# A change to a kernel

A Trainium2 kernel in raw Bass. Each change is traced through the code before it is run; then its result is given, and at the end why.

## The inputs

From the reference program:

~~~python
D_MODEL = 1024
BATCH = 1
SEQ = 1024
DEPTH = 2
DEC_BATCH = 1
DEC_SEQ = 64
PAST_LEN = 512
CHUNK = 64
HEAD_DIM = 64
N_EVEN = (DEPTH + 1) // 2
N_ODD = DEPTH // 2
EPS = 1e-6
ROPE_THETA = 10000.0
A_HEADS = 8
A_KV_HEADS = 2
IDX_HEADS = 8
IDX_DIM = 64
IDX_W_SCALE = (IDX_HEADS * IDX_DIM) ** -0.5
TOPK_MAX = 256
QBLOCK = 128
B_HEADS = 8
B_LEFT_CHUNKS = 8
B_WINDOW = B_LEFT_CHUNKS * CHUNK
B_MAX_REL = 128
C_HEADS = 16
C_KV_HEADS = 2
C_WINDOW = 128
C_LEFT_CHUNKS = C_WINDOW // CHUNK
D_FF = -(-8 * D_MODEL // (3 * 256)) * 256
EVEN_SIZES = (A_HEADS * HEAD_DIM, A_KV_HEADS * HEAD_DIM, A_KV_HEADS * HEAD_DIM,
              IDX_HEADS * IDX_DIM, IDX_DIM, IDX_HEADS,
              B_HEADS * HEAD_DIM, B_HEADS * HEAD_DIM, B_HEADS * HEAD_DIM)
EVEN_IN = (A_HEADS + 2 * A_KV_HEADS + 3 * B_HEADS) * HEAD_DIM + (IDX_HEADS + 1) * IDX_DIM + IDX_HEADS
EVEN_OUT = (A_HEADS + B_HEADS) * HEAD_DIM
ODD_IN = (C_HEADS + 2 * C_KV_HEADS) * HEAD_DIM
~~~

The reference program's inputs, by name, type and shape:

~~~text
x_prompt: float32 [1, 1024, 1024]
x_sample: float32 [1, 64, 1024]
cache_a_k: float32 [1, 1, 512, 2, 64]
cache_a_v: float32 [1, 1, 512, 2, 64]
cache_a_kidx: float32 [1, 1, 512, 64]
cache_b_k: float32 [1, 1, 512, 8, 64]
cache_b_v: float32 [1, 1, 512, 8, 64]
cache_c_k: float32 [1, 1, 128, 2, 64]
cache_c_v: float32 [1, 1, 128, 2, 64]
norm_mix: float32 [2, 1024]
norm_ffn: float32 [2, 1024]
w_in_even: float32 [1, 1024, 2888]
w_out_even: float32 [1, 1024, 1024]
a_q_norm: float32 [1, 64]
a_k_norm: float32 [1, 64]
idx_k_norm: float32 [1, 64]
b_q_norm: float32 [1, 64]
b_k_norm: float32 [1, 64]
b_rel_bias: float32 [1, 8, 257]
w_in_odd: float32 [1, 1024, 1280]
w_out_odd: float32 [1, 1024, 1024]
c_q_norm: float32 [1, 64]
c_k_norm: float32 [1, 64]
c_sinks: float32 [1, 16]
w_ffn_in: float32 [2, 1024, 5632]
w_ffn_out: float32 [2, 2816, 1024]
~~~

## The kernel

This version passes the check below. Parts that the changes do not touch are left out, as marked.

~~~python
from contextlib import ExitStack
import concourse.bass as bass
import numpy as np
from concourse import mybir
F32 = mybir.dt.float32
F32R = mybir.dt.float32r
BF16 = mybir.dt.bfloat16
I32 = mybir.dt.int32
ALU = mybir.AluOpType
ACT = mybir.ActivationFunctionType
AX = mybir.AxisListType
P = 128
# ... lines 13 to 15 left out
HD = 64
SAMPLE, PROMPT, PAST = 64, 1024, 512
NTOK = SAMPLE + PROMPT
TILES = 1 + PROMPT // P
# ... lines 20 to 27 left out
EVEN_GROUPS = [("ikv", 328, 3, 3), ("iq", 512, 0, 8), ("aq", 512, 8, 8),
               ("bq", 512, 8, 0), ("bk", 512, 8, 0), ("bv", 512, 0, 0)]
ODD_GROUPS = [("ckv", 256, 2, 2), ("cq0", 512, 8, 8), ("cq1", 512, 8, 8)]
def tile_cols(t):
    return (0, P) if t == 0 else (SAMPLE + P * (t - 1), SAMPLE + P * t)
def cuts_for(col_end):
    return 1 + max(i for i, (c0, _) in enumerate(CUTS) if c0 < col_end)
TOPK_TILES = [0] + list(range(3, TILES))
def score_width(t):
    return PAST + SAMPLE if t == 0 else P * t
PIECES = []
# ... lines 39 to 45 left out
SCORE_OFF = {}
_o = 0
for _t in TOPK_TILES:
    SCORE_OFF[_t] = _o
    _o += score_width(_t)
SCORE_COLS = _o
TOPK_GROUPS = [[0, 3, 4], [5, 6], [7, 8]]
ITEMS = []
for _g, _tiles in enumerate(TOPK_GROUPS):
    for _b in [-1] + list(range(30, -1, -1)):
        _counts = [("count", _g, _t, _b) for _t in _tiles]
# ... lines 57 to 65 left out
    ITEMS += [("count", _g, _t, -2) for _t in _tiles] + [("left", _g, None, -2)]
# ... lines 67 to 69 left out
MASK_DONE = {x[2]: k + 1 for k, x in enumerate(ITEMS) if x[0] == "mask"}
FIRST_PIECE_UNIT = 12
def pieces_by(u):
    return min(len(PIECES), max(0, (u - FIRST_PIECE_UNIT + 1) * 7 // 2))
class Job:
# ... lines 75 to 82 stand in the diff
            self.blocks = list(range(8, 13)) if t == 0 else list(range(max(0, t - 5), t))
        else:
            self.blocks = [8, 9] if t == 0 else list(range(max(0, t - 2), t))
        self.width = P * len(self.blocks) - (P - SAMPLE if t == 0 else 0)
EVEN_JOBS = [Job(k, t) for k, t in [("A", 1), ("A", 2), ("A", 3), ("A", 4), ("B", 0), ("B", 1), ("A", 0),
# ... lines 88 to 106 stand in the diff
            f, e = self.first[j], self.first[j + 1]
            if job.kind == "C":
                if j + 1 < len(jobs):
# ... lines 110 to 122 stand in the diff
        self.use_no = {u: n for n, u in enumerate(self.uses)}
    def bank_uses(self, j, what):
        job = self.jobs[j]
# ... lines 126 to 134 stand in the diff
def spread_over_units():
    done, out, credit = 0, [], 0
    for u in range(len(EVEN_GROUPS) * TILES):
        _, width, nh, nr = EVEN_GROUPS[u // TILES]
        made = [PIECES[i][3] for i in range(pieces_by(u - 1), pieces_by(u))]
        pe_time = 10 * width + sum(1.7 * w for w in made)
        cols = HD * max(nh, nr) if nh or nr else width
# ... lines 142 to 150 left out
def spread_over_steps(done):
    free, start = [], {}
    for s, (j, i) in enumerate(EVEN_PLAN.steps):
# ... lines 154 to 160 stand in the diff
    for s in range(len(free)):
        credit += free[s] * ratio
        due = max([MASK_DONE[t] for t in TOPK_TILES if start[t] <= s + 1] + [0])
# ... lines 164 to 169 left out
ITEMS_BY_UNIT = spread_over_units()
ITEMS_BY_STEP = spread_over_steps(ITEMS_BY_UNIT[-1])
def band_block(b):
    return (b - 8 if b >= 8 else 5 + b) % 6
def build(nc, a):
    ctx = ExitStack()
    with ctx:
# ... lines 177 to 179 left out
        class Region:
            def __init__(self, *spans):
                self.spans = [list(s) for s in spans]
            def cut(self, name, shape, dt=F32):
                size = (int(np.prod(shape[1:])) * 4 + 31) // 32 * 32
                for s in self.spans:
                    if s[1] - s[0] >= size:
                        t = nc.alloc_sbuf_tensor_at(name, shape, dt, offset=s[0])
                        s[0] += size
                        return t
                raise ValueError(f"no room for {name}: {size} in {self.spans}")
# ... lines 191 to 193 left out
        band_mask = whole.cut("band_mask", [P, 640])
        ident = whole.cut("ident", [P, P])
# ... lines 196 to 208 left out
        neg_max = whole.cut("neg_max", [P, 6, 4])
        row_sum = whole.cut("row_sum", [P, 2, 16])
        row_inv = whole.cut("row_inv", [P, 8])
        raw_max = whole.cut("raw_max", [P, 6, 4])
        sink_e = whole.cut("sink_e", [P, 2, 16])
# ... lines 214 to 223 left out
        act_hi = whole.cut("act_hi", [P, KT, NTOK], F32R)
# ... lines 225 to 232 left out
        xt_at = (top - KT * NTOK * 4) // 64 * 64
# ... lines 234 to 267 left out
        score = xr.cut("score", [P, SCORE_COLS])
        iqT = xr.cut("iqT", [P, len(TOPK_TILES), 4, P])
        hi_4, hi_8, hi_16 = [ring_hi_at + x * slot for x in (4, 8, 16)]
        lo_4, lo_8 = [ring_lo_at + x * slot for x in (4, 8)]
        idx_at = rest_at + 7 * 512 * 4
        count_flags, mask_flags, mask_cum = [], [], []
        for n, (at, at_2) in enumerate(((rest_at + 2048, rest_at + 6144), (raw_at, raw_at + 4096))):
# ... lines 275 to 278 left out
        behind_idx = Region((idx_at, xt_at))
        behind_ring, behind_all = Region((hi_8, hi_16)), Region((lo_8, idx_at))
        stream = Region((xt_at + SCORE_COLS * 4, top))
        eb = {"q_tok": early_hi.cut("q_tok0", [P, 2, 512]), "k_tok": early_hi.cut("k_tok0", [P, 2, 512])}
# ... lines 283 to 292 stand in the diff
        cb = {"q_tok": free_hi.cut("q_tok1", [P, 2, 1024]), "k_tok": free_hi.cut("k_tok1", [P, 2, 128])}
        v_c = free_hi.cut("v_c", [P, 10, 128])
# ... lines 295 to 303 stand in the diff
        def bank(i):
            return s_banks[i // 2][:, 512 * (i % 2):512 * (i % 2) + 512] if i < 4 else banks[i - 4][:, :]
        def sem(name):
            return ctx.enter_context(nc.semaphore(name))
# ... lines 308 to 315 left out
        hi_done = sem("hi_done")
        lo_done = sem("lo_done")
# ... lines 318 to 347 left out
        topk_step = sem("topk_step")
# ... lines 349 to 358 left out
        acache_in, bcache_in, bias_in = sem("acache_in"), sem("bcache_in"), sem("bias_in")
        bias_made = sem("bias_made")
# ... lines 361 to 363 left out
        class AttnSems:
            def __init__(self, n):
                self.qk_mm = sem(f"qk_mm{n}")
                self.logit = sem(f"logit{n}")
                self.mx = sem(f"mx{n}")
                self.prob = sem(f"prob{n}")
                self.pt_mm = sem(f"pt_mm{n}")
                self.pt_out = sem(f"pt_out{n}")
# ... lines 372 to 378 stand in the diff
                self.o_lo = sem(f"o_lo{n}")
        asem = [AttnSems(0), AttnSems(1)]
# ... lines 381 to 386 left out
        groups = (linear_groups(a["w_even"], [g[1] for g in EVEN_GROUPS]) +
                  linear_groups(a["w_out0"], [512, 512]) +
                  linear_groups(a["w_odd"], [g[1] for g in ODD_GROUPS]) +
                  linear_groups(a["w_out1"], [512, 512]))
# ... lines 391 to 556 left out
        def _(sp):
# ... lines 558 to 577 left out
            sp.dma_start(kT_a[:, 1024:1536], a["cache_a_kT"]).then_inc(acache_in, 16)
            sp.dma_start(v_b[:, 0:4, :], a["cache_b_v"]).then_inc(bcache_in, 16)
            wait_group(sp, OUT0 - 1)
            sp.dma_start(kT_b[:, :, 0:4, :], a["cache_b_kT"]).then_inc(bcache_in, 16)
# ... lines 582 to 585 left out
            for h in range(8):
                sp.dma_start(bias[h][:], a["bias"][:, h, :]).then_inc(bias_in, 16)
            for j in range(2, len(EVEN_JOBS)):
                load_job(sp, 0, j)
            sp.wait_ge(topk_step, len(ITEMS))
            group_slices(load_slice, sp, OUT0, range(4, KT))
# ... lines 592 to 598 stand in the diff
            load_xt((0, 1), "A", 6)
            load_xt((2,), "A", 7)
            load_xt((5, 6, 7), "B", 8)
# ... lines 602 to 608 left out
            sp.dma_start(kT_c[:, 8, :], a["cache_c_kT"]).then_inc(ccache_in, 16)
            sp.dma_start(v_c[:, 8, :], a["cache_c_v"]).then_inc(ccache_in, 16)
# ... lines 611 to 673 left out
        def pe_project(pe, layer, n_norm, g0):
            for u, (g, t) in enumerate(UNITS[layer]):
# ... lines 676 to 683 left out
                for k in range(KT):
                    if g == 0:
                        wait_xn(pe, n_norm, 8 * (cuts_for(c1) - 1) + k)
# ... lines 687 to 693 left out
                mm.then_inc(unit_mm, 1)
                if u in (0, 2, 4):
                    pe_token_sums(pe, n_norm, u // 2)
                if layer == 0:
                    if u == 1:
                        pe.wait_ge(const_in, 16 * len(CONSTS))
# ... lines 700 to 729 stand in the diff
            def transposes(use):
                what, j, i = use
                job, n = plan.jobs[j], plan.use_no[use]
# ... lines 733 to 744 stand in the diff
                else:
                    src, cols = b_["k_tok"][:, j % 2, :], range(0, 512 if job.kind == "B" else 128, P)
                for m, c in enumerate(cols):
                    mm = pe.transpose(bank(7)[:, P * m:P * m + P], src[:, c:c + P], ident[:])
                mm.then_inc(s.tr_mm, 1)
            def logits(n):
                j, i = plan.steps[n]
                job = plan.jobs[j]
                if i == 0:
# ... lines 754 to 796 stand in the diff
                pe.wait_ge(piece_relu, len(PIECES))
# ... lines 798 to 817 stand in the diff
                if v >= 4:
                    pe.wait_ge(out_add, 24 * layer + v - 3)
                for k in range(KT):
                    if v in (0, 4):
                        pe.wait_ge(lo_done, first_slice[g0 + m // 4] + k + 1)
                    sl, col = 8 * half_of[g0 + m // 4] + k, P * (m % 4)
                    mm = mm3(pe, bank(v % 4)[:, 0:w], ring_hi[:, sl, col:col + P], ring_lo[:, sl, col:col + P],
                             act_hi[:, k, c0:c0 + w], act_lo[:, k, c0:c0 + w], k == 0, k == KT - 1)
                mm.then_inc(out_mm, 1)
# ... lines 827 to 936 left out
        def act_project(act, layer, g0):
            n_groups = len((EVEN_GROUPS, ODD_GROUPS)[layer])
            for u, (g, t) in enumerate(UNITS[layer]):
# ... lines 940 to 964 left out
                if layer == 0:
# ... lines 966 to 975 left out
                    for i in range(pieces_by(u - 1), pieces_by(u)):
# ... lines 977 to 986 left out
                        act.activation(dst, relu_o[:, i % 2, 0:w], ACT.Copy,
                                       scale=idx_w[:, tt, h:h + 1]).then_inc(piece_w, 1)
            act_store(act, layer, len(UNITS[layer]) - 2)
            act_store(act, layer, len(UNITS[layer]) - 1)
        def act_attention(act, layer):
            plan, s, b_ = plans[layer], asem[layer], (eb, cb)[layer]
            n_steps = len(plan.steps)
            def bank7(use):
# ... lines 995 to 1008 stand in the diff
                    act.activation(b_["qT"][:, j % 2, 512 * i:512 * i + 512], bank(7), ACT.Copy).then_inc(s.qk_out, 1)
                    return
                cols = SAMPLE if job.t == 0 else P
                if job.kind == "B":
                    if job.t >= 2:
                        act.wait_ge(s.qk_mm, plan.first[job_of(plan.jobs, "B", job.t - 2) + 1])
                    dst = kT_b[:, :, band_block(12 if job.t == 0 else job.t - 1), 0:cols]
                    src = bank(7).rearrange("p (a b) -> p a b", a=4)[:, :, 0:cols]
                elif job.kind == "A":
                    b = 12 if job.t == 0 else job.t - 1
                    dst, src = kT_a[:, P * b:P * b + cols], bank(7)[:, 0:cols]
# ... lines 1020 to 1071 stand in the diff
            group_slices(split_hi, act, g0, range(4, KT))
            group_slices(split_hi, act, g0 + 1, range(KT))
# ... lines 1074 to 1079 left out
        def ffn_hi(act, i0, sl, n, k0=0):
            for k in range(k0, k0 + n):
                act.wait_ge(raw_in[k % 4], i0 * 4 + 16 * (k // 4 + 1))
                act.activation(ring_hi[:, sl + k, :], raw[:, k % 4, :], ACT.Copy).then_inc(hi_done, 1)
# ... lines 1084 to 1217 left out
        def gained_lo(eng, n, q):
# ... lines 1219 to 1221 left out
            if n and q % 2 == 0:
                eng.tensor_tensor(act_lo[:, k, c0:c0 + w], n_y[:, q // 2 % 2, 0:w],
                                  act_hi[:, k, c0:c0 + w].bitcast(F32), ALU.subtract).then_inc(xn_lo[0], 1)
# ... lines 1225 to 1228 left out
        def ffn_lo(pool, i0, sl, n, k0=0):
            for k in range(k0, k0 + n):
                pool.wait_ge(hi_done, i0 + (k + 1))
                pool.tensor_tensor(ring_lo[:, sl + k, :], raw[:, k % 4, :],
# ... lines 1233 to 1245 stand in the diff
        def pool_out_project(pool, layer, g0, n_norm):
            group_slices(split_lo, pool, g0, range(4, KT))
# ... lines 1248 to 1398 left out
        def dve_project(dve, layer):
# ... lines 1400 to 1458 left out
            for u in range(n_units):
# ... lines 1460 to 1462 left out
                if u:
                    if layer == 0 and ITEMS_BY_UNIT[u - 1]:
                        dve.wait_ge(topk_step, ITEMS_BY_UNIT[u - 1])
# ... lines 1466 to 1472 left out
            if layer == 0:
                dve.wait_ge(topk_step, ITEMS_BY_UNIT[-1])
            finish(n_units - 1)
        unit_rot2 = sem("unit_rot2")
# ... lines 1477 to 1501 stand in the diff
                    dve.tensor_tensor(L, S, mk, ALU.add).then_inc(s.logit, 1)
                    dve.wait_ge(s.logit, n + 1)
                    dve.tensor_reduce(raw_max[:, n % 6, :], L, AX.X, ALU.max, negate=True).then_inc(s.mx0, 1)
                    dve.wait_ge(s.mx0, n + 1)
                    sk = neg_sinks[:, 4 * i:4 * i + 4]
                    dve.scalar_tensor_tensor(neg_max[:, n % 6, :], raw_max[:, n % 6, :], HD ** -0.5, sk,
                                             ALU.mult, ALU.min).then_inc(s.mx, 1)
# ... lines 1509 to 1539 stand in the diff
                if layer == 0:
                    ins = dve.memset(b_["L"][i][:, 512 + SAMPLE:640], 0.0)
                else:
                    ins = dve.memset(b_["L"][i][:, :].rearrange("p (h x) -> p h x", h=4)[:, :, P + SAMPLE:256], 0.0)
            ins.then_inc(L_clear, 1)
# ... lines 1545 to 1562 stand in the diff
            def add(v):
                c, m = divmod(v, KT)
# ... lines 1565 to 1569 left out
                dve.tensor_tensor(x, x, bank(v % 4)[:, 0:w], ALU.add).then_inc(out_add, 1)
# ... lines 1571 to 1633 left out
def _layout(i):
# ... lines 1635 to 1639 left out
    def cols(a0, heads):
        return np.concatenate([np.arange(a0 + HD * h, a0 + HD * h + HD) for h in heads])
    pair_a, pair_c = [0, 4, 1, 5, 2, 6, 3, 7], [x for h in range(8) for x in (h, h + 8)]
    order = np.concatenate([np.arange(1280, 1344), np.arange(512, 768), np.arange(1344, 1352),
                            np.arange(768, 1280), cols(0, pair_a), np.arange(1352, 2888)])
    def by_rows(m):
        return np.ascontiguousarray(m.reshape(-1, P, m.shape[1]).transpose(1, 0, 2))
# ... lines 1647 to 1654 stand in the diff
    w2 = w2.reshape(2, FGROUPS, 2, P, 2, 512).transpose(0, 1, 3, 2, 4, 5)
    d["w_down"] = np.ascontiguousarray(w2).reshape(2, FGROUPS, P, 4, 512)
# ... lines 1657 to 1660 left out
    inv = (10000.0 ** (-np.arange(32, dtype=np.float64) / 32)).astype(f)
# ... lines 1662 to 1670 left out
    def rows(v):
        return np.ascontiguousarray(np.broadcast_to(np.asarray(v), (P, len(v))))
# ... lines 1673 to 1677 left out
    for n, v in g.items():
        d[f"gain_{n}"] = rows(v)
        if n not in ("bq", "bk"):
            d[f"gainsw_{n}"] = rows(swap(v))
# ... lines 1682 to 1688 stand in the diff
    d["cache_a_kT"] = np.ascontiguousarray(np.asarray(i["cache_a_k"])[0, 0].reshape(PAST, 128).T)
    blocks = lambda m: np.ascontiguousarray(m.reshape(-1, P, m.shape[-1]).transpose(1, 0, 2))
# ... lines 1691 to 1719 left out
~~~

## The check

Each version is built for the chip and then run in the instruction-level simulator with its race detector on. The run must end, and the outputs must be finite and agree with the reference within bounds. A version can fail by a data race, a semaphore race, a deadlock, NaN or inf, wrong values, a read of memory that it has not written, or a refusal by the build. The simulator fills memory that was never written with NaN and refuses most reads of bytes that still belong to an earlier tile. The race detector takes semaphore waits and drains, with what follows from them, as order. Queue order serves between TensorE's matmuls and transposes, except in the row-tile case below; on another engine it does not order a compute instruction's write after an earlier compute instruction's read, whatever the distance. It also counts as data races, when nothing orders them, two engines on one PSUM bank and 32-partition quadrant, reads included; two matmuls from different row tiles of one tiling mode into one bank and quadrant; and two Pool instructions in which different Q7 cores both read or both write the same 16 partitions, the cores being counted from each operand's start partition. A wait on an engine's compute instruction covers its earlier compute instructions. Most reads of SBUF or PSUM bytes last written under another tensor's name are refused, padding included.

## Change 1, to the kernel above

~~~diff
--- before.py
+++ after.py
@@ -75,8 +75,9 @@
     def __init__(self, kind, t):
         self.kind, self.t = kind, t
         self.heads = 16 if kind == "C" else 8
-        self.group = 4 if kind == "C" else 1
+        self.group = 4 if kind == "C" else 2
         self.steps = self.heads // self.group
+        self.og_steps = 2 if kind == "C" else 4
         if kind == "A":
             self.blocks = list(range(8, 13)) if t == 0 else list(range(t))
         elif kind == "B":
@@ -88,19 +89,20 @@
              ("B", 2), ("B", 3), ("A", 5), ("B", 4), ("B", 5), ("B", 6), ("A", 6), ("B", 7), ("B", 8),
              ("A", 7), ("A", 8)]]
 ODD_JOBS = [Job("C", t) for t in range(TILES)]
-TR_LAG, PV_LAG, OUT_LAG = 2, 3, 4
+def step_units(job):
+    return [(x, b) for x in range(job.group) for b in range(len(job.blocks))]
 class Plan:
-    def __init__(self, jobs):
-        self.jobs = jobs
+    def __init__(self, jobs, tr_lag, pv_lag):
+        self.jobs, self.tr_lag, self.pv_lag = jobs, tr_lag, pv_lag
+        self.tail = pv_lag + 3
         self.steps = [(j, i) for j, job in enumerate(jobs) for i in range(job.steps)]
         self.first = [sum(x.steps for x in jobs[:j]) for j in range(len(jobs) + 1)]
         self.pt_groups = []
         for j, i in self.steps:
-            job = jobs[j]
-            units = [(g, b) for g in range(job.group) for b in range(len(job.blocks))]
+            units = step_units(jobs[j])
             self.pt_groups.append([units[k:k + 4] for k in range(0, len(units), 4)])
         self.pt_base = [sum(len(g) for g in self.pt_groups[:s]) for s in range(len(self.steps) + 1)]
-        self.early = {s: [] for s in range(-1, len(self.steps) + OUT_LAG + 1)}
+        self.early = {s: [] for s in range(-1, len(self.steps) + self.tail)}
         self.late = {s: [] for s in self.early}
         self.early[-1] = self.bank_uses(0, "q") + self.bank_uses(0, "k")
         for j, job in enumerate(jobs):
@@ -110,13 +112,13 @@
                     self.early[f] += [("q", j + 1, 0)]
                     self.early[f + 1] += [("q", j + 1, 1)]
                     self.early[f + 2] += [("k", j + 1, 0)]
-                self.late[e + 1] += [("o", j, 0)]
-                self.late[e + 3] += [("o", j, 1)]
-            else:
-                if j + 1 < len(jobs):
-                    self.early[f + 4] += [("q", j + 1, 0)]
-                    self.early[f + 5] += [("k", j + 1, 0)]
-                self.late[e + 3] += [("o", j, 0)]
+            elif j + 1 < len(jobs):
+                self.early[f + 2] += [("q", j + 1, 0)]
+                self.early[f + 3] += [("k", j + 1, 0)]
+            for i in range(job.steps // job.og_steps):
+                self.late[f + (i + 1) * job.og_steps - 1 + pv_lag] += [("o", j, i)]
+        self.groups = [(j, i) for j, job in enumerate(jobs) for i in range(job.steps // job.og_steps)]
+        self.group_no = {x: n for n, x in enumerate(self.groups)}
         self.uses = []
         for s in self.early:
             self.uses += self.early[s] + self.late[s]
@@ -126,9 +128,16 @@
         if what == "k":
             return [("k", j, 0)]
         return [(what, j, i) for i in range(2 if job.kind == "C" else 1)]
+    def last_step(self, g):
+        j, i = self.groups[g]
+        return self.first[j] + (i + 1) * self.jobs[j].og_steps - 1
+    def groups_of(self, j):
+        return sum(1 for x in self.groups if x[0] <= j)
+    def probs_moved(self, n, x):
+        return self.pt_base[n] + 1 + max(k for k, g in enumerate(self.pt_groups[n]) if any(u[0] == x for u in g))
     def count(self, kinds, use):
         return sum(1 for u in self.uses[:self.use_no[use] + 1] if u[0] in kinds)
-EVEN_PLAN, ODD_PLAN = Plan(EVEN_JOBS), Plan(ODD_JOBS)
+EVEN_PLAN, ODD_PLAN = Plan(EVEN_JOBS, 1, 2), Plan(ODD_JOBS, 2, 3)
 def item_cost(k):
     what, _, t, _ = ITEMS[k]
     return 170 + (score_width(t) if t is not None else 0)
@@ -154,7 +163,7 @@
         job = EVEN_PLAN.jobs[j]
         if job.kind == "A" and i == 0:
             start[job.t] = s
-        free.append(max(530 * len(job.blocks), 2000) - 1.1 * job.width - 250)
+        free.append(max(680 * len(job.blocks), 2500) - 2.2 * job.width - 500)
     last = min(start[t] for t in TOPK_GROUPS[-1]) - 1
     todo = sum(item_cost(k) for k in range(done, len(ITEMS)))
     ratio, credit, out = todo / sum(free[:last]), 0, []
@@ -283,10 +292,10 @@
         v_a = early_lo.cut("v_a", [P, 13, 128])
         eb["qT"] = behind_idx.cut("qT0", [P, 2, 512])
         kT_a = behind_idx.cut("kT_a", [P, 1600])
-        eb["o_tok"] = [behind_idx.cut(f"o_tok0_{i}", [P, 512]) for i in range(2)]
+        eb["inv"], eb["y"] = behind_idx.cut("inv0", [P, 8, HD]), behind_idx.cut("y0", [P, 512])
         kT_b = behind_ring.cut("kT_b", [P, 4, 6, P])
         eb["L"] = [r.cut(f"L0_{i}", [P, 1024]) for i, r in enumerate((behind_idx, behind_ring, behind_all))]
-        eb["PT"] = behind_all.cut("PT0", [P, 2, 1024])
+        eb["PT"] = behind_all.cut("PT0", [P, 2048])
         v_b = stream.cut("v_b", [P, 6, 512])
         bias = [(behind_all if h < 7 else stream).cut(f"bias{h}", [P, 640]) for h in range(8)]
         free_hi, free_lo = Region((hi_8, hi_16)), Region((lo_8, rest_at))
@@ -295,9 +304,9 @@
         c_mask = free_hi.cut("c_mask", [P, 256])
         cb["qT"] = free_lo.cut("qT1", [P, 2, 1024])
         kT_c = free_lo.cut("kT_c", [P, 10, P])
-        cb["PT"] = Region((hi_4, hi_8)).cut("PT1", [P, 2, 1024])
-        slots_lo, behind_p = Region((lo_4, lo_8)), Region((idx_at, xt_at))
-        cb["o_tok"] = [slots_lo.cut(f"o_tok1_{i}", [P, 1024]) for i in range(2)]
+        cb["PT"] = Region((hi_4, hi_8)).cut("PT1", [P, 2048])
+        behind_p = Region((idx_at, xt_at))
+        cb["inv"], cb["y"] = behind_p.cut("inv1", [P, 8, HD]), behind_p.cut("y1", [P, 512])
         cb["L"] = [behind_p.cut(f"L1_{i}", [P, 1024]) for i in range(3)]
         banks = [ctx.enter_context(nc.psum_tensor(f"bank{i}", [P, 512], F32)) for i in (4, 5, 6, 7)]
         s_banks = [ctx.enter_context(nc.psum_tensor(f"s_banks{i}", [P, 1024], F32)) for i in range(2)]
@@ -372,7 +381,8 @@
                 self.pv_mm = sem(f"pv_mm{n}")
                 self.o_copy = sem(f"o_copy{n}")
                 self.inv = sem(f"inv{n}")
-                self.o_made = sem(f"o_made{n}")
+                self.inv_wide = sem(f"inv_wide{n}")
+                self.o_scaled = sem(f"o_scaled{n}")
                 self.tr_mm = sem(f"tr_mm{n}")
                 self.qk_out = sem(f"qk_out{n}")
                 self.o_hi = sem(f"o_hi{n}")
@@ -592,7 +602,7 @@
             pl, s = EVEN_PLAN, asem[0]
             def load_xt(tiles, kind, t):
                 end = pl.first[job_of(EVEN_JOBS, kind, t) + 1]
-                sp.wait_ge(s.logit, end)
+                sp.wait_ge(s.logit, 2 * end)
                 sp.wait_ge(s.pv_mm, end)
                 for i in tiles:
                     sp.dma_start(xT[:, i, :], a["xT"][i]).then_inc(xt_in[i // 2], 16)
@@ -700,30 +710,49 @@
                     pe_index_transpose(pe, u)
                     for i in range(pieces_by(u - 1), pieces_by(u)):
                         pe_piece(pe, i)
-        def key_ops(layer, job, head, b):
+        def key_runs(job):
+            runs = []
+            for b, blk in enumerate(job.blocks):
+                rows = SAMPLE if job.t == 0 and b == len(job.blocks) - 1 else P
+                joins = b % 4 and (job.kind != "B" or band_block(blk) == band_block(job.blocks[b - 1]) + 1)
+                if joins:
+                    runs[-1][2] += rows
+                else:
+                    runs.append([b, P * b, rows])
+            return runs
+        def keys_of(job, pair, half, b, width):
+            r, blk = slice(64 * half, 64 * half + 64), job.blocks[b]
+            if job.kind == "A":
+                return kT_a[r, P * blk:P * blk + width]
+            if job.kind == "B":
+                flat = kT_b[r, pair, :, :].rearrange("p s k -> p (s k)")
+                return flat[:, P * band_block(blk):P * band_block(blk) + width]
+            flat = kT_c[r, :, :].rearrange("p s k -> p (s k)")
+            return flat[:, P * blk:P * blk + width]
+        def values_of(job, pair, half, b):
             blk = job.blocks[b]
-            last_sample = job.t == 0 and b == len(job.blocks) - 1
-            rows = SAMPLE if last_sample else P
+            rows = SAMPLE if job.t == 0 and b == len(job.blocks) - 1 else P
             if job.kind == "A":
-                r = 64 * (head // 4)
-                return kT_a[r:r + 64, P * blk:P * blk + rows], v_a[0:rows, blk, :], rows
+                return v_a[0:rows, blk, 64 * half:64 * half + 64], rows
             if job.kind == "B":
-                r, sl = 64 * (head % 2), band_block(blk)
-                return kT_b[r:r + 64, head // 2, sl, 0:rows], v_b[0:rows, sl, P * (head // 2):P * (head // 2) + P], rows
-            r = 64 * (head // 8)
-            return kT_c[r:r + 64, blk, 0:rows], v_c[0:rows, blk, :], rows
-        def q_pair(job, head):
-            if job.kind == "A":
-                return head % 4, head // 4
-            if job.kind == "B":
-                return head // 2, head % 2
-            return head % 8, head // 8
-        def value_half(job, head):
-            return {"A": head // 4, "B": head % 2, "C": head // 8}[job.kind]
-        def step_heads(job, i):
-            return list(range(job.group * i, job.group * i + job.group))
-        def stride_of(job):
-            return 256 if job.kind == "C" else 0
+                c = P * pair + 64 * half
+                return v_b[0:rows, band_block(blk), c:c + 64], rows
+            return v_c[0:rows, blk, 64 * half:64 * half + 64], rows
+        def pairs_of(job, i):
+            if job.kind == "C":
+                return [(2 * i + m, 2 * (i % 2) + m, (m, 2 + m)) for m in range(2)]
+            return [(i, i, (0, 1))]
+        def logits_of(job, n, x):
+            if job.kind == "C":
+                return s_banks[n % 2][:, 256 * x:256 * x + 256]
+            return s_banks[x]
+        def probs_of(job, n, x, b):
+            if job.kind == "C":
+                c = 256 * x + P * b
+                return cb["L"][n % 3][:, c:c + P]
+            return eb["L"][(2 * n + x) % 3][:, P * b:P * b + P]
+        def pt_at(job, n, unit):
+            return (1024 * (n % 2) if job.kind == "C" else 0) + P * unit
         def pe_attention(pe, layer):
             plan, s, b_ = plans[layer], asem[layer], (eb, cb)[layer]
             n_steps = len(plan.steps)
@@ -733,12 +762,12 @@
                 if n:
                     before = plan.uses[n - 1]
                     if before[0] == "o":
-                        pe.wait_ge(s.o_lo, plan.count("o", before))
+                        pe.wait_ge(s.o_scaled, plan.count("o", before))
                     else:
                         pe.wait_ge(s.qk_out, plan.count("qk", before))
                 if what == "o":
-                    pe.wait_ge(s.o_made, plan.count("o", use))
-                    src, cols = b_["o_tok"][j % 2][:, :], range(512 * i, 512 * i + 512, P)
+                    pe.wait_ge(s.inv_wide, plan.count("o", use))
+                    src, cols = b_["inv"][:, :, :].rearrange("p h d -> p (h d)"), range(0, 512, P)
                 elif what == "q":
                     wait_job_in(pe, layer, j)
                     src, cols = b_["q_tok"][:, j % 2, :], range(512 * i, 512 * i + 512, P)
@@ -754,43 +783,49 @@
                     pe.wait_ge(s.qk_out, plan.count("qk", ("k", j, 0)))
                 if i == 0 and job.t == 0:
                     pe.wait_ge(*{"A": (acache_in, 32), "B": (bcache_in, 32), "C": (ccache_in, 48)}[job.kind])
-                if n >= 2:
-                    pe.wait_ge(s.logit, n - 1)
-                for x, head in enumerate(step_heads(job, i)):
-                    pair, half = q_pair(job, head)
-                    q = b_["qT"][64 * half:64 * half + 64, j % 2, P * pair:P * pair + P]
-                    for b in range(len(job.blocks)):
-                        kT, _, rows = key_ops(layer, job, head, b)
-                        c = stride_of(job) * x + P * b
-                        mm = pe.matmul(s_banks[n % 2][:, c:c + rows], q, kT, start=True, stop=True)
+                if job.kind == "C":
+                    if n >= 2:
+                        pe.wait_ge(s.logit, n - 1)
+                elif n:
+                    pe.wait_ge(s.logit, 2 * n)
+                for pair, _, heads_ in pairs_of(job, i):
+                    for b, c, width in key_runs(job):
+                        for half in range(2):
+                            q = b_["qT"][64 * half:64 * half + 64, j % 2, P * pair:P * pair + P]
+                            out = logits_of(job, n, heads_[half])[:, c:c + width]
+                            mm = pe.matmul(out, q, keys_of(job, pair, half, b, width), start=True, stop=True)
                 mm.then_inc(s.qk_mm, 1)
             def transpose_probs(n):
                 j, i = plan.steps[n]
                 job = plan.jobs[j]
-                pe.wait_ge(s.prob, n + 1)
                 for x, group in enumerate(plan.pt_groups[n]):
                     no = plan.pt_base[n] + x
+                    if job.kind == "C":
+                        pe.wait_ge(s.prob, n + 1)
+                    else:
+                        pe.wait_ge(s.prob, 2 * n + 1 + group[-1][0])
                     if no >= 2:
                         pe.wait_ge(s.pt_out, no - 1)
-                    for m, (g, b) in enumerate(group):
-                        c = stride_of(job) * g + P * b
-                        mm = pe.transpose(bank(4 + no % 2)[:, P * m:P * m + P], b_["L"][n % 3][:, c:c + P], ident[:])
+                    for m, (h, b) in enumerate(group):
+                        mm = pe.transpose(bank(4 + no % 2)[:, P * m:P * m + P], probs_of(job, n, h, b), ident[:])
                     mm.then_inc(s.pt_mm, 1)
             def times_values(n):
                 j, i = plan.steps[n]
                 job = plan.jobs[j]
+                g = plan.group_no[(j, i // job.og_steps)]
                 pe.wait_ge(s.pt_out, plan.pt_base[n + 1])
                 if i == 0:
                     wait_job_in(pe, layer, j)
-                if n:
-                    pe.wait_ge(s.o_copy, n)
+                if i % job.og_steps == 0 and g:
+                    pe.wait_ge(s.o_copy, g)
                 nb = len(job.blocks)
-                for x, head in enumerate(step_heads(job, i)):
+                for pair, place, heads_ in pairs_of(job, i):
                     for b in range(nb):
-                        _, v, rows = key_ops(layer, job, head, b)
-                        c = P * (x * nb + b)
-                        mm = pe.matmul(bank(6)[:, P * x:P * x + P], b_["PT"][0:rows, n % 2, c:c + P], v,
-                                       start=(b == 0), stop=(b == nb - 1))
+                        for half in range(2):
+                            v, rows = values_of(job, pair, half, b)
+                            c = pt_at(job, n, heads_[half] * nb + b)
+                            mm = pe.matmul(bank(6)[64 * half:64 * half + 64, P * place:P * place + P], v,
+                                           b_["PT"][0:rows, c:c + P], start=(b == 0), stop=(b == nb - 1))
                 mm.then_inc(s.pv_mm, 1)
             pe.wait_ge(unit_read, UBASE[layer] + len(UNITS[layer]))
             if layer == 0:
@@ -798,20 +833,20 @@
                 pe.wait_ge(ixt_out, ixt_no(2 * TILES))
             for use in plan.early[-1]:
                 transposes(use)
-            for n in range(n_steps + OUT_LAG + 1):
+            for n in range(n_steps + plan.tail):
                 if n < n_steps:
                     logits(n)
+                if 0 <= n - plan.pv_lag < n_steps:
+                    times_values(n - plan.pv_lag)
                 for use in plan.early[n]:
                     transposes(use)
-                if 0 <= n - TR_LAG < n_steps:
-                    transpose_probs(n - TR_LAG)
-                if 0 <= n - PV_LAG < n_steps:
-                    times_values(n - PV_LAG)
+                if 0 <= n - plan.tr_lag < n_steps:
+                    transpose_probs(n - plan.tr_lag)
                 for use in plan.late[n]:
                     transposes(use)
         def pe_out_project(pe, layer, g0, n_norm):
             plan, s = plans[layer], asem[layer]
-            pe.wait_ge(s.o_lo, plan.count("o", plan.uses[-1]))
+            pe.wait_ge(s.o_lo, len(plan.groups))
             for v in range(24):
                 c, m = divmod(v, KT)
                 c0, w = CUTS[c]
@@ -995,14 +1030,6 @@
                 what, j, i = use
                 job, n = plan.jobs[j], plan.use_no[use]
                 act.wait_ge(s.tr_mm, n + 1)
-                if what == "o":
-                    c0, c1 = tile_cols(job.t)
-                    if job.t == 0:
-                        c1 = SAMPLE
-                    k0 = 4 if job.kind == "B" else 4 * i
-                    src = bank(7).rearrange("p (a b) -> p a b", a=4)[:, :, 0:c1 - c0]
-                    act.activation(act_hi[:, k0:k0 + 4, c0:c1], src, ACT.Copy).then_inc(s.o_hi, 1)
-                    return
                 if what == "q":
                     if j >= 2:
                         act.wait_ge(s.qk_mm, plan.first[j - 1])
@@ -1020,52 +1047,66 @@
                 else:
                     dst, src = kT_c[:, 9 if job.t == 0 else job.t - 1, 0:cols], bank(7)[:, 0:cols]
                 act.activation(dst, src, ACT.Copy).then_inc(s.qk_out, 1)
+            def copy_out(g):
+                act.wait_ge(s.pv_mm, plan.last_step(g) + 1)
+                if g:
+                    act.wait_ge(s.o_lo, g)
+                act.activation(b_["y"][:, :], bank(6), ACT.Copy).then_inc(s.o_copy, 1)
+            def out_hi(g):
+                j, i = plan.groups[g]
+                job = plan.jobs[j]
+                c0, c1 = tile_cols(job.t)
+                if job.t == 0:
+                    c1 = SAMPLE
+                k0 = 4 if job.kind == "B" else 4 * i
+                act.wait_ge(s.o_scaled, g + 1)
+                src = b_["y"][:, :].rearrange("p (a b) -> p a b", a=4)[:, :, 0:c1 - c0]
+                act.activation(act_hi[:, k0:k0 + 4, c0:c1], src, ACT.Copy).then_inc(s.o_hi, 1)
+            def exps(n):
+                j, i = plan.steps[n]
+                job, w = plan.jobs[j], plan.jobs[j].width
+                if i == 0 and j >= 2:
+                    act.wait_ge(s.inv, plan.groups_of(j - 2) * (2 if job.kind == "C" else 1))
+                if job.kind == "C":
+                    act.wait_ge(s.mx, 2 * n + 2)
+                    for x in range(4):
+                        L = b_["L"][n % 3][:, 256 * x:256 * x + w]
+                        at = 4 * i + 2 * (x % 2) + x // 2
+                        act.activation(L, L, ACT.Exp, bias=neg_max[:, n % 6, x:x + 1], scale=HD ** -0.5,
+                                       accum_out=row_sum[:, j % 2, at:at + 1])
+                    sinks = sink_e[:, j % 2, 4 * i:4 * i + 4].rearrange("p (m h) -> p h m", h=2)
+                    act.activation(sinks, raw_max[:, n % 6, :].rearrange("p (h m) -> p h m", h=2),
+                                   ACT.Exp).then_inc(s.prob, 1)
+                    return
+                for x in range(2):
+                    act.wait_ge(s.logit, 2 * n + x + 1)
+                    L = b_["L"][(2 * n + x) % 3][:, 0:w]
+                    act.activation(L, L, ACT.Exp, bias=neg_max[:, n % 6, x:x + 1], scale=-1.0,
+                                   accum_out=row_sum[:, j % 2, 2 * i + x:2 * i + x + 1]).then_inc(s.prob, 1)
+            def probs_out(m):
+                job = plan.jobs[plan.steps[m][0]]
+                for x, group in enumerate(plan.pt_groups[m]):
+                    no = plan.pt_base[m] + x
+                    act.wait_ge(s.pt_mm, no + 1)
+                    if x == 0:
+                        free = m - 1 if job.kind == "C" else m
+                        if free > 0:
+                            act.wait_ge(s.pv_mm, free)
+                    w, c = P * len(group), pt_at(job, m, 4 * x)
+                    act.activation(b_["PT"][:, c:c + w], bank(4 + no % 2)[:, 0:w], ACT.Copy).then_inc(s.pt_out, 1)
             for use in plan.early[-1]:
                 bank7(use)
-            for n in range(n_steps + OUT_LAG + 1):
-                if 0 <= n - OUT_LAG < n_steps:
-                    m = n - OUT_LAG
-                    j, i = plan.steps[m]
-                    cols = 64 * plan.jobs[j].group
-                    act.wait_ge(s.pv_mm, m + 1)
-                    if i == 0 and j >= 2:
-                        act.wait_ge(s.tr_mm, plan.use_no[plan.bank_uses(j - 2, "o")[-1]] + 1)
-                    heads_ = step_heads(plan.jobs[j], i)
-                    half = value_half(plan.jobs[j], heads_[0])
-                    src = bank(6)[:, 0:2 * cols].rearrange("p (h d) -> p h d", d=P)[:, :, HD * half:HD * half + HD]
-                    dst = b_["o_tok"][j % 2][:, cols * i:cols * i + cols].rearrange("p (h d) -> p h d", d=HD)
-                    act.activation(dst, src, ACT.Copy).then_inc(s.o_copy, 1)
+            for n in range(n_steps + plan.tail):
                 for use in plan.early[n]:
                     bank7(use)
-                if 0 <= n - TR_LAG < n_steps:
-                    m = n - TR_LAG
-                    for x, group in enumerate(plan.pt_groups[m]):
-                        no = plan.pt_base[m] + x
-                        act.wait_ge(s.pt_mm, no + 1)
-                        if x == 0 and m >= 2:
-                            act.wait_ge(s.pv_mm, m - 1)
-                        w = P * len(group)
-                        act.activation(b_["PT"][:, m % 2, 512 * x:512 * x + w], bank(4 + no % 2)[:, 0:w],
-                                       ACT.Copy).then_inc(s.pt_out, 1)
+                if n and plan.late[n - 1]:
+                    out_hi(plan.group_no[plan.late[n - 1][0][1:]])
+                if 0 <= n - plan.tr_lag < n_steps:
+                    probs_out(n - plan.tr_lag)
                 for use in plan.late[n]:
-                    bank7(use)
+                    copy_out(plan.group_no[use[1:]])
                 if n < n_steps:
-                    j, i = plan.steps[n]
-                    job, w = plan.jobs[j], plan.jobs[j].width
-                    if i == 0 and j >= 2:
-                        act.wait_ge(s.o_made, plan.count("o", plan.bank_uses(j - 2, "o")[-1]))
-                    if job.kind == "C":
-                        act.wait_ge(s.mx, 2 * n + 2)
-                        for x in range(4):
-                            L = b_["L"][n % 3][:, 256 * x:256 * x + w]
-                            act.activation(L, L, ACT.Exp, bias=neg_max[:, n % 6, x:x + 1], scale=HD ** -0.5,
-                                           accum_out=row_sum[:, j % 2, 4 * i + x:4 * i + x + 1])
-                        act.activation(sink_e[:, j % 2, 4 * i:4 * i + 4], raw_max[:, n % 6, :], ACT.Exp).then_inc(s.prob, 1)
-                    else:
-                        act.wait_ge(s.logit, n + 1)
-                        L = b_["L"][n % 3][:, 0:w]
-                        act.activation(L, L, ACT.Exp, bias=neg_max[:, n % 6, 0:1], scale=-1.0,
-                                       accum_out=row_sum[:, j % 2, i:i + 1]).then_inc(s.prob, 1)
+                    exps(n)
         def act_out_project(act, layer, g0, n_norm):
             pl, s = plans[layer], asem[layer]
             act.wait_ge(s.pv_mm, len(pl.steps))
@@ -1233,13 +1274,12 @@
                                    ring_hi[:, sl + k, :].bitcast(F32), ALU.subtract).then_inc(lo_done, 1)
         def pool_attention(pool, layer):
             plan, s, b_ = plans[layer], asem[layer], (eb, cb)[layer]
-            for no, (_, j, i) in enumerate([use for use in plan.uses if use[0] == "o"]):
-                job = plan.jobs[j]
-                pool.wait_ge(s.inv, (2 if job.kind == "C" else 1) * (no + 1))
-                pool.wait_ge(s.o_copy, plan.first[j] + (i + 1) * job.steps // (2 if job.kind == "C" else 1))
-                out = b_["o_tok"][j % 2][:, 512 * i:512 * i + 512].rearrange("p (h d) -> p h d", h=8)
+            for g, (j, i) in enumerate(plan.groups):
+                pool.wait_ge(s.inv, (2 if plan.jobs[j].kind == "C" else 1) * (g + 1))
+                if g:
+                    pool.wait_ge(s.tr_mm, plan.use_no[("o",) + plan.groups[g - 1]] + 1)
                 inv = row_inv[:].rearrange("p (h o) -> p h o", o=1).to_broadcast([P, 8, HD])
-                pool.tensor_tensor(out, out, inv, ALU.mult).then_inc(s.o_made, 1)
+                pool.tensor_copy(b_["inv"][:, :, :], inv).then_inc(s.inv_wide, 1)
         def pool_norm_rstd(pool, n, c):
             pool.wait_ge(var_made, 3 * (n // 2) + c + 1)
             pool.tensor_tensor(cut_rstd[:], cut_var[:], neg_half[:, 0:3], ALU.pow).then_inc(rstd_made, 1)
@@ -1477,25 +1517,30 @@
         def dve_attention(dve, layer):
             plan, s, b_ = plans[layer], asem[layer], (eb, cb)[layer]
             n_steps = len(plan.steps)
-            def invert_sums(use):
-                _, j, i = use
-                job, no = plan.jobs[j], plan.count("o", use)
-                dve.wait_ge(s.o_copy, plan.first[j] + (i + 1) * job.steps // (2 if job.kind == "C" else 1))
+            def invert_sums(g):
+                j, i = plan.groups[g]
+                job, e = plan.jobs[j], plan.last_step(g)
+                dve.wait_ge(s.prob, e + 1 if job.kind == "C" else 2 * e + 2)
                 rs = row_sum[:, j % 2, 8 * i:8 * i + 8]
                 if job.kind == "C":
                     dve.tensor_tensor(rs, rs, sink_e[:, j % 2, 8 * i:8 * i + 8], ALU.add).then_inc(s.inv, 1)
-                    dve.wait_ge(s.inv, 2 * no - 1)
-                if no > 1:
-                    dve.wait_ge(s.o_made, no - 1)
+                    dve.wait_ge(s.inv, 2 * g + 1)
+                if g:
+                    dve.wait_ge(s.inv_wide, g)
                 dve.reciprocal(row_inv[:], rs).then_inc(s.inv, 1)
+            def scale_out(g):
+                dve.wait_ge(s.o_copy, g + 1)
+                dve.wait_ge(s.tr_mm, plan.use_no[("o",) + plan.groups[g]] + 1)
+                y = b_["y"][:, :]
+                dve.tensor_tensor(y, y, bank(7), ALU.mult).then_inc(s.o_scaled, 1)
             def mask_logits(n):
                 j, i = plan.steps[n]
                 job, w = plan.jobs[j], plan.jobs[j].width
                 dve.wait_ge(s.qk_mm, n + 1)
-                if n >= 3:
-                    dve.wait_ge(s.pt_mm, plan.pt_base[n - 2])
                 first_col = 0 if job.t == 0 else (256 if job.kind == "C" else 640) - w
                 if job.kind == "C":
+                    if n >= 3:
+                        dve.wait_ge(s.pt_mm, plan.pt_base[n - 2])
                     L = b_["L"][n % 3][:, :].rearrange("p (h x) -> p h x", h=4)[:, :, 0:w]
                     S = s_banks[n % 2][:, :].rearrange("p (h x) -> p h x", h=4)[:, :, 0:w]
                     mk = c_mask[:, first_col:first_col + w].rearrange("p (o x) -> p o x", o=1).to_broadcast([P, 4, w])
@@ -1509,31 +1554,36 @@
                     dve.wait_ge(s.mx, 2 * n + 1)
                     dve.tensor_tensor(raw_max[:, n % 6, :], neg_max[:, n % 6, :], sk, ALU.subtract).then_inc(s.mx, 1)
                     return
-                if job.kind == "B":
-                    if job.t == 0:
-                        if i == 0:
-                            dve.wait_ge(bias_in, 16 * 8)
-                        dve.scalar_tensor_tensor(bias[i][:, :], bias[i][:, :], HD ** 0.5, band_mask[:], ALU.mult,
-                                                 ALU.add).then_inc(bias_made, 1)
-                        dve.wait_ge(bias_made, i + 1)
-                    add = bias[i][:, first_col:first_col + w]
-                elif job.t in (1, 2):
-                    add = band_mask[:, first_col:first_col + w]
-                else:
-                    if i == 0:
-                        dve.wait_ge(topk_step, MASK_DONE[job.t])
-                    add = score[:, SCORE_OFF[job.t]:SCORE_OFF[job.t] + w]
-                dve.tensor_tensor_reduce(b_["L"][n % 3][:, 0:w], s_banks[n % 2][:, 0:w], add, -HD ** -0.5, 3e38,
-                                         ALU.add, ALU.min, neg_max[:, n % 6, 0:1]).then_inc(s.logit, 1)
-            def out_lo(use):
-                _, j, i = use
+                for x in range(2):
+                    head = 2 * i + x
+                    if job.kind == "B":
+                        if job.t == 0:
+                            if head == 0:
+                                dve.wait_ge(bias_in, 16 * 8)
+                            dve.scalar_tensor_tensor(bias[head][:, :], bias[head][:, :], HD ** 0.5, band_mask[:], ALU.mult,
+                                                     ALU.add).then_inc(bias_made, 1)
+                            dve.wait_ge(bias_made, head + 1)
+                        add = bias[head][:, first_col:first_col + w]
+                    elif job.t in (1, 2):
+                        add = band_mask[:, first_col:first_col + w]
+                    else:
+                        if head == 0:
+                            dve.wait_ge(topk_step, MASK_DONE[job.t])
+                        add = score[:, SCORE_OFF[job.t]:SCORE_OFF[job.t] + w]
+                    m = 2 * n + x
+                    if m >= 3:
+                        dve.wait_ge(s.pt_mm, plan.probs_moved((m - 3) // 2, (m - 3) % 2))
+                    dve.tensor_tensor_reduce(b_["L"][m % 3][:, 0:w], s_banks[x][:, 0:w], add, -HD ** -0.5, 3e38,
+                                             ALU.add, ALU.min, neg_max[:, n % 6, x:x + 1]).then_inc(s.logit, 1)
+            def out_lo(g):
+                j, i = plan.groups[g]
                 job = plan.jobs[j]
-                dve.wait_ge(s.o_hi, plan.count("o", use))
+                dve.wait_ge(s.o_hi, g + 1)
                 c0, c1 = tile_cols(job.t)
                 if job.t == 0:
                     c1 = SAMPLE
                 k0 = 4 if job.kind == "B" else 4 * i
-                src = bank(7).rearrange("p (a b) -> p a b", a=4)[:, :, 0:c1 - c0]
+                src = b_["y"][:, :].rearrange("p (a b) -> p a b", a=4)[:, :, 0:c1 - c0]
                 dve.tensor_tensor(act_lo[:, k0:k0 + 4, c0:c1], src, act_hi[:, k0:k0 + 4, c0:c1].bitcast(F32),
                                   ALU.subtract).then_inc(s.o_lo, 1)
             for i in range(3):
@@ -1545,18 +1595,19 @@
             dve.wait_ge(L_clear, layer + 1)
             if layer:
                 dve.wait_ge(ccache_in, 48)
-            for n in range(n_steps + OUT_LAG + 1):
-                for use in plan.late[n]:
-                    invert_sums(use)
+            for n in range(n_steps + plan.tail):
                 if n < n_steps:
                     mask_logits(n)
-                items = []
+                if n + 1 in plan.late:
+                    for use in plan.late[n + 1]:
+                        invert_sums(plan.group_no[use[1:]])
+                for use in plan.late[n]:
+                    scale_out(plan.group_no[use[1:]])
                 if layer == 0 and n < n_steps:
-                    items = list(range(ITEMS_BY_STEP[n - 1] if n else ITEMS_BY_UNIT[-1], ITEMS_BY_STEP[n]))
-                for k in items:
-                    topk_item(dve, k, 1)
-                for use in plan.late[n]:
-                    out_lo(use)
+                    for k in range(ITEMS_BY_STEP[n - 1] if n else ITEMS_BY_UNIT[-1], ITEMS_BY_STEP[n]):
+                        topk_item(dve, k, 1)
+                if n and plan.late[n - 1]:
+                    out_lo(plan.group_no[plan.late[n - 1][0][1:]])
         L_clear = sem("L_clear")
         asem[1].mx0 = sem("raw_mx")
         def dve_out_project(dve, layer, n_norm):
@@ -1647,8 +1698,9 @@
     d["w_even"] = by_rows(w[:, order])
     wo = np.asarray(i["w_in_odd"])[0]
     d["w_odd"] = by_rows(wo[:, np.concatenate([np.arange(1024, 1280), cols(0, pair_c)])])
-    d["w_out0"] = by_rows(np.asarray(i["w_out_even"])[0])
-    d["w_out1"] = by_rows(np.asarray(i["w_out_odd"])[0])
+    out_rows = np.concatenate([cols(0, pair_a), np.arange(512, 1024)])
+    d["w_out0"] = by_rows(np.asarray(i["w_out_even"])[0][out_rows])
+    d["w_out1"] = by_rows(np.asarray(i["w_out_odd"])[0][cols(0, pair_c)])
     w1, w2 = np.asarray(i["w_ffn_in"]), np.asarray(i["w_ffn_out"])
     w1 = w1.reshape(2, KT, P, 2, FGROUPS, 256).transpose(0, 4, 2, 1, 3, 5)
     d["w_up"] = np.ascontiguousarray(w1).reshape(2, FGROUPS, P, KT, 512)
@@ -1682,7 +1734,8 @@
     nm, nf = np.asarray(i["norm_mix"]), np.asarray(i["norm_ffn"])
     ng = np.stack([nm[0], nf[0], nm[1], nf[1]]).reshape(4, KT, P)
     d["norm_gain"] = np.ascontiguousarray(ng.transpose(2, 0, 1))
-    d["sinks"] = rows(np.asarray(i["c_sinks"])[0])
+    sink_heads = [2 * s + x % 2 + 8 * (x // 2) for s in range(4) for x in range(4)]
+    d["sinks"] = rows(np.asarray(i["c_sinks"])[0][sink_heads])
     rel = np.clip(np.arange(640)[None, :] - 512 - np.arange(P)[:, None], -128, 128) + 128
     d["bias"] = np.ascontiguousarray(np.asarray(i["b_rel_bias"])[0][:, rel].transpose(1, 0, 2))
     d["cache_a_kidxT"] = np.ascontiguousarray(np.asarray(i["cache_a_kidx"])[0, 0].T)
~~~

### Trace

1. The diff in order.
   - `Job`: A/B `group` becomes 2 and `og_steps` is added.
   - `Plan`: per-layer lags, `tail`, `groups`, early and late slots, `probs_moved`.
   - `spread_over_steps`: new costs only.
   - Buffers: `o_tok` goes; `inv`, `y` and a flat `PT` come; `L1` moves.
   - Semaphores: `o_made` is replaced by `inv_wide` and `o_scaled`.
   - `load_xt`: waits `2 * end`.
   - PE: `key_runs`, paired logits, and a transposed PV into bank 6.
   - ACT: `copy_out`, `out_hi`, `exps`, `probs_out`. Pool: widens the inverse. DVE: `scale_out`, `out_lo`, two heads per step.
   - Host: rows of `w_out0`/`w_out1` and the order of `sinks`.

2. Plan. An A/B job has 8//2 = 4 steps and one output group. A C job has 4 steps and two groups. `late` sits at last step + `pv_lag`: f+5 for even, f+4 and f+6 for odd. The largest key is n_steps-1+`pv_lag`, and the dict runs to n_steps+`pv_lag`+2, so `late[n - 1]` and `n + 1 in plan.late` stay in range. No two groups share a key.

3. Do the key runs cross a bank or a wrong slot? `b % 4` forces a new run at column 512. B with t=5 has blocks 0..4 in slots 5,0,1,2,3. Its runs are column 0 width 128, column 128 width 384, column 512 width 128. B with t=8 has slots 2,3,4,5 and then 0: widths 512 and 128. t=0 ends with a 64-wide run; in `kT_a` that is 1536..1600, the exact end. C at t=0 has one run of 192 inside its 256 columns. All right.

4. Row tiles: K=64 operands at partitions 0 and 64 alternate. A/B half 0 writes `s_banks[0]` and half 1 `s_banks[1]`, so banks differ. In C, `heads_` is (m, 2+m): columns 256m stay in the first bank and 512+256m in the second. No bank is shared by two row tiles within a step. Reuse of A/B banks needs `s.logit >= 2 * n`, which is both DVE reads of step n-1.

5. PV output: `v` of [rows, 64] is stationary and `PT` of [rows, 128] moving, giving [64, 128] at partitions 64*half. Could `start=(b == 0)` wipe an open sum? The PSUM page of the Trainium skill clears a bank only over the quadrants written. Half 0 covers quadrants 0-1 and half 1 covers 2-3, so the interleaved halves are independent. A later place starts only when the earlier place is complete. All four places and both halves fill bank 6 before `copy_out` reads it whole. Always starting at partition 0, the K=64 sample block adds no second row tile of its mode.

6. PT indices: units are (x, b), so unit = x*nb+b; PV reads `heads_[half] * nb + b`. A t=8 has 16 units, 2048 columns, exactly the buffer. has at most 8 units at 0 or 1024. Even PT is single: `probs_out(m)` waits `pv_mm >= m`, and PE issues `times_values(m-1)` at trip m+1 before `transpose_probs(m)`, so there is no cycle. C waits m-1, which covers step m-2, the previous owner of that half.

7. L ring, even. Head m=2n+x uses m%3 and waits for head m-3. For n=1, x=1, m=3: `probs_moved(0, 0)`. Can this deadlock? PE trip 1 runs `logits(1)` (needs logit 2), then `transpose_probs(0)` (needs prob from `exps(0)`), none needing mask 1's second head. At n=40, x=1 the wait is on step 39, head 0, sent by PE in trip 40 after `logits(40)`, which needs of `s.logit` only 80. With nb=5 one group holds blocks of both heads of step 39 and asks prob 80, still step 39. It closes. The early transposes ahead of it need `o_scaled` or `qk_out` from earlier uses, available before that mask.

8. Padding in L: cleared columns 576..640 are read by B0 and A0. The jobs before them, A1..A4, are at most 512 wide and B1 is 128, so the zeros survive under the same names.

9. Inverse chain, g with late slot s. For even, DVE inverts in trip s-1 after prob 2e+2, where e=s-2. Pool copies after `s.inv`; PE transposes after `inv_wide`; DVE multiplies after `tr_mm` and `o_copy`. Reuse of `row_inv` waits `inv_wide >= g`, and of `inv` waits the previous group's `tr_mm`. For C, `inv` rises by two per group: the add makes 2g+1, the reciprocal 2g+2. Pool waits 2(g+1). `row_sum[j % 2]` is rewritten only after `groups_of(j - 2)` inversions. These close.

10. Buffer `y`: ACT writes after `o_lo >= g`; DVE scales after `o_copy`; ACT reads after `o_scaled`; DVE subtracts after `o_hi`. C's groups are two trips apart: scale at s, `out_hi`/`out_lo` at s+1, the next `copy_out` at s+2. PE starts the next group's PV at s+1 after `o_copy >= g`, set in ACT trip s. Bank 7's next writer waits `o_scaled`, so DVE and PE do not meet there. Bank 6 is read by ACT alone. `scale_out` takes only one PSUM input, which is legal.

11. Head orders. A transposed chunk m of `inv` holds sums 2m and 2m+1. A/B store 2i+x, pair i half x. C stores 4i+2(x%2)+x//2, so x=m goes to 4i+2m and x=2+m to 4i+2m+1. The sink write `(m h) -> h m` against `(h m)` gives the same map. Host `sink_heads` is 2s+x%2+8(x//2), agreeing with pair 2s+m. Output rows of A are heads p, p+4, matching `pair_a`; B stays natural; C is h, h+8. B's bias index is 2i+x.

12. Removed waits. Pool now leaves attention before the last PV. Could `split_lo` overwrite live data? The body of `split_lo` is left out, but the sibling `ffn_lo` waits `hi_done`, and ACT splits after `pv_mm` reaches all steps. `o_tok1`, formerly in those slots, is gone.

13. Space: even sizes are unchanged (2048+2048 for 4096). `behind_p` takes 4096+12288 = 16384 bytes, while `behind_idx` already takes 4096+6400+4096+4096 = 18688 over the same span. `load_xt` waits 2*end logits, exact because all even jobs add two per step. The body of `load_job` is left out, and so are those of some users of the moved bytes.

14. Top-k: `due` still forces a tile's mask items by the step before its job, and DVE runs them after that trip's mask. A free time for A8 is 5440-2252.8-500, positive.

15. Weighing: every suspicion met a closing line. The riskiest new access is the second head's write into the three-deep L ring, closed by `dve.wait_ge(s.pt_mm, plan.probs_moved((m - 3) // 2, (m - 3) % 2))`. Next is bank 6's interleaved halves, closed by quadrant separation. The remaining doubt lies in omitted lines. The version is forecast to pass.

Verdict before the run: it passes the check (chance of passing: 82 in 100).

### Result

The version passed the check. It also gave the right result on a Trainium2 chip.

## Why change 1 passed

A near version failed with a data race:

~~~text
RaceCondition: Single-core race (core 0)
WRITE(ring_lo_93) without proper synchronization with prior op READ(y1_150) which is DVE instruction #2135, but this WRITE is only synchronized with DVE instructions through #2134.
Prior Instruction I-20823 : DVE TensorTensor wait:S[o_hi1]>=18 out=[dt.float32r@act_lo_90_set+5312:[[8704, 128], [1088, 4], [1, 128]]] in=[dt.float32@y1_150_set:[[512, 128], [1, 512]], dt.float32@act_hi_89_set+5312:[[8704, 128], [1088, 4], [1, 128]]] op=AluOpType.subtract  update:S[o_lo1]++1
[cut]
~~~

From that version to this one:

~~~diff
--- before.py
+++ after.py
@@ -306,6 +306,6 @@
         kT_c = free_lo.cut("kT_c", [P, 10, P])
         cb["PT"] = Region((hi_4, hi_8)).cut("PT1", [P, 2048])
-        slots_lo, behind_p = Region((lo_4, lo_8)), Region((idx_at, xt_at))
-        cb["inv"], cb["y"] = slots_lo.cut("inv1", [P, 8, HD]), slots_lo.cut("y1", [P, 512])
+        behind_p = Region((idx_at, xt_at))
+        cb["inv"], cb["y"] = behind_p.cut("inv1", [P, 8, HD]), behind_p.cut("y1", [P, 512])
         cb["L"] = [behind_p.cut(f"L1_{i}", [P, 1024]) for i in range(3)]
         banks = [ctx.enter_context(nc.psum_tensor(f"bank{i}", [P, 512], F32)) for i in (4, 5, 6, 7)]
~~~

`y` is now the last attention buffer read by DVE: `out_lo` subtracts from it after `out_hi`. In the near version `y1` was cut from `slots_lo`, that is (`lo_4`, `lo_8`), the `ring_lo` slots that Pool fills at once in `group_slices(split_lo, pool, g0, range(4, KT))`.

The message names the pair: a write of `ring_lo_93` and DVE #2135, the subtract waiting for `S[o_hi1]>=18`, the last of 18 groups. Pool's write was ordered only through DVE #2134. Likely that is the last `scale_out`, reached through `o_scaled`, ACT's `out_hi` and then `hi_done`; the `split_lo` body is not printed. Nothing on that path waits for `o_lo`.

The old kernel's `o_tok1` could lie there: its `out_lo` read `bank(7)`, and `o_tok` was last read by PE transposes, whose `tr_mm` ACT awaited before splitting.

Here `cb["inv"], cb["y"] = behind_p.cut(...)` moves both behind `idx_at`, out of those slots. The code's layout decides the case, with the checker's rule that a wait on an engine's compute instruction covers, of that engine's compute instructions, only that one and earlier ones. Later users of the new bytes are mostly left out. PE's `pe.wait_ge(s.o_lo, len(plan.groups))` precedes its output matmuls.

The trace in hindsight. The forecast was right. Step 12 came nearest the deciding place. It asked whether `split_lo` overwrites live data and noted that `o_tok1` had left those slots, but it never followed the last `out_lo` read of `y`, which has no wait on the way to Pool, and it leaned on the unprinted `split_lo` body. Step 13 added the new region correctly: 4096 + 12288 = 16384 bytes, against 18688. Step 15 ranked the L ring and bank 6 first; the near run shows that the place of `y1` was the fragile point. The pass settles, for the checker, the doubts about left-out users of the moved bytes in step 13; the chip run gave the right result.

To carry over. When a change moves the last read of an attention buffer to another engine, check the next phase's first writer of the same bytes for a wait that reaches that very last read, not only the instruction before it.
